# A change to a kernel

A Trainium2 kernel in Tile. Each change is traced through the code before it is run; then its result is given, and at the end why.

## The inputs

From the reference program:

~~~python
D_MODEL = 1024
BATCH = 1
SEQ = 1024
DEPTH = 1
D_CONV = D_MODEL // 2
D_POOL = D_MODEL // 2
D_SC = D_MODEL // 2
CONV_A_K = 31
SC_K = 3
POOL_WINDOWS = (2, 4, 8, 16)
N_POOL_GROUPS = len(POOL_WINDOWS)
POOL_GROUP_DIM = D_POOL // N_POOL_GROUPS
POOL_OUT_DIM = D_MODEL // N_POOL_GROUPS
MAX_WINDOW = max(POOL_WINDOWS)
N_BRANCH = 3
PROJ_SPLITS = (D_CONV, 2 * D_CONV, 2 * D_CONV + D_POOL, 2 * D_CONV + D_POOL + D_SC,
               2 * D_CONV + D_POOL + 2 * D_SC, 2 * D_CONV + D_POOL + 3 * D_SC)
D_IN_PROJ = 2 * D_CONV + D_POOL + 3 * D_SC + N_BRANCH * D_MODEL
N_MEM = 256
XATTN_HEADS = 4
XATTN_HEAD_DIM = D_MODEL // XATTN_HEADS
MOE_GROUPS = 4
EXPERTS_PER_GROUP = 4
N_EXPERTS = MOE_GROUPS * EXPERTS_PER_GROUP
EXPERT_TOP_K = 2
D_EXPERT = D_MODEL // 4
EPS = 1e-6
kernel_name = "hybrid_gated_conv_pool_shortconv_hiermoe"
~~~

The reference program's inputs, by name, type and shape:

~~~text
x: float32 [1, 1024, 1024]
mem: float32 [1, 256, 1024]
norm_mix_g: float32 [1, 1024]
w_in: float32 [1, 1024, 6144]
conv_a_w: float32 [1, 31, 512]
conv_a_b: float32 [1, 512]
ln_a_g: float32 [1, 512]
ln_a_b: float32 [1, 512]
w_a_out: float32 [1, 512, 1024]
w_pool_grp: float32 [1, 4, 128, 256]
pool_scale: float32 [1, 1024]
conv_c_w: float32 [1, 3, 512]
w_c_out: float32 [1, 512, 1024]
w_o: float32 [1, 1024, 1024]
norm_x_g: float32 [1, 1024]
norm_mem_g: float32 [1, 1024]
w_xq: float32 [1, 1024, 1024]
w_xkv: float32 [1, 1024, 2048]
w_xo: float32 [1, 1024, 1024]
norm_ffn_g: float32 [1, 1024]
w_rg: float32 [1, 1024, 4]
b_rg: float32 [1, 4]
w_re: float32 [1, 1024, 16]
b_re: float32 [1, 16]
w_e_gate: float32 [1, 16, 1024, 256]
w_e_up: float32 [1, 16, 1024, 256]
w_e_down: float32 [1, 16, 256, 1024]
norm_f_g: float32 [1024]
~~~

## The kernel

This version passes the check below. Parts that the changes do not touch are left out, as marked.

~~~python
from contextlib import ExitStack
import concourse.bass as bass
import concourse.tile as tile
from concourse import mybir
from concourse.bass import ds
from concourse.masks import make_identity
from concourse._compat import with_exitstack
F32 = mybir.dt.float32
F32R = mybir.dt.float32r
BF16 = mybir.dt.bfloat16
I32 = mybir.dt.int32
AF = mybir.ActivationFunctionType
OP = mybir.AluOpType
AX = mybir.AxisListType
PSUM = bass.MemoryType.PSUM
DRAM = bass.MemoryType.DRAM
P = 128
D = 1024
S = 1024
KD = D // P
NT = S // P
NMEM = 256
NH = 4
NE = 16
TAPS = 31
PADA = TAPS - 1
PADP = 16
EPS = 1e-6
BIG = 1e30
NBLK = S // P
ORDER = [0, 4, 8, 12, 1, 5, 9, 13, 2, 6, 10, 14, 3, 7, 11, 15]
NF = 14
NB_MORE = NF * (NBLK - 2) + (NE - NF) * NBLK
CW = {}
# ... lines 35 to 39 left out
NCOL = _off
class Split:
    def __init__(self, hi, lo):
        self.hi = hi
        self.lo = lo
    def __getitem__(self, i):
        return Split(self.hi[i], self.lo[i])
def mm3(nc, outs, lhs, rhs, first, last):
    for o, r in zip(outs, rhs):
        nc.tensor.matmul(o, lhsT=lhs.hi, rhs=r.hi, start=first, stop=False)
    for o, r in zip(outs, rhs):
        nc.tensor.matmul(o, lhsT=lhs.hi, rhs=r.lo, start=False, stop=False)
    for o, r in zip(outs, rhs):
        nc.tensor.matmul(o, lhsT=lhs.lo, rhs=r.hi, start=False, stop=last)
class Stream:
    def __init__(self, nc, raw_pool, raw_tag, rings, items, queue):
        self.nc = nc
        self.raws_of = lambda i: (raw_pool, raw_tag, 3)
        self.units_of = lambda i: (nc.scalar, nc.vector)
        self.rings = rings
        self.rings_of = lambda i: self.rings[i % len(self.rings)]
        self.items = items
        self.queue = queue
        self.raw = {}
        self.got = {}
        self.n_dma = 0
        self.n_split = 0
    def load_to(self, n):
        n = min(n, len(self.items))
        while self.n_dma < n:
# ... lines 70 to 72 left out
            if isinstance(r, tuple):
                pool, tag, nb = r
                r = pool.tile([P, D], F32, tag=tag, bufs=nb, name=f"raw{i}")
# ... lines 76 to 79 left out
    def split_to(self, n):
        n = min(n, len(self.items))
        self.load_to(n)
        nc = self.nc
        while self.n_split < n:
            i = self.n_split
            pool, th, tl, nb = self.rings_of(i)
            hi = pool.tile([P, D], F32R, tag=th, bufs=nb, name=f"wh{i}")
            lo = pool.tile([P, D], F32R, tag=tl, bufs=nb, name=f"wl{i}")
            raw = self.raw.pop(i)
            w = raw.shape[1]
            hi = hi[:, :w]
            lo = lo[:, :w]
            g = self.items[i][1]
            if g is None:
                e_hi, e_lo = self.units_of(i)
                if e_hi is nc.scalar:
                    e_hi.copy(hi, raw)
                else:
                    e_hi.tensor_copy(hi, raw)
                e_lo.tensor_tensor(lo, raw, hi.bitcast(F32), op=OP.subtract)
            else:
                nc.scalar.activation(hi, raw, AF.Copy, scale=g)
                nc.vector.scalar_tensor_tensor(lo, raw, g, hi.bitcast(F32), op0=OP.mult, op1=OP.subtract)
            self.got[i] = Split(hi, lo)
            self.n_split += 1
    def get(self, i):
        self.split_to(i + 1)
        return self.got[i]
@with_exitstack
def kernel_body(ctx: ExitStack, tc: tile.TileContext, x, mem, rows, cols, w_in, w_ac,
# ... lines 111 to 114 left out
    dram = ctx.enter_context(tc.tile_pool(name="dram", bufs=1, space=DRAM))
    kv_d = dram.tile([4, P, D], F32, name="kv_d")
    x1_d = dram.tile([S, D], F32, name="x1_d")
    t_d = dram.tile([S + P, D], F32, name="t_d")
    x2_d = dram.tile([S + P, D], F32, name="x2_d")
    blk_d = dram.tile([NB_MORE * P + P, 2], I32, name="blk_d")
    row_d = dram.tile([NB_MORE * P, 6], I32, name="row_d")
    const = ctx.enter_context(tc.tile_pool(name="const", bufs=1))
    psums = ctx.enter_context(ExitStack())
    acc = psums.enter_context(tc.tile_pool(name="acc", bufs=3, space=PSUM))
    sm = psums.enter_context(tc.tile_pool(name="sm", bufs=2, space=PSUM))
    small = ctx.enter_context(tc.tile_pool(name="small", bufs=2))
    minus_half = small.tile([P, 2 * NT], F32, tag="mh", bufs=1, name="minus_half")
    def acc_tile(name):
        t = acc.tile([P, D], F32, tag="acc", name=name)
        return t
    def halves(ap):
        return [ap[:, 0:512], ap[:, 512:1024]]
    ident = const.tile([P, P], F32, name="ident")
    colt = const.tile([P, NCOL + 1], F32, name="colt")
    onesm = const.tile([P, P], F32, name="onesm")
    epst = colt[:, NCOL:NCOL + 1]
    def col(name, i=0):
        c = CW[name] + i
        return colt[:, c:c + 1]
    def rstd_of(ss, name, n=1, y=None, base=EPS):
        pool = small if y is None else mo
        v = pool.tile([P, NT], F32, tag="v", bufs=2, name=f"v_{name}")[:, :n]
        if y is None:
            y = pool.tile([P, NT], F32, tag="y", bufs=2, name=f"y_{name}")[:, :n]
        pool_e.tensor_scalar(v, ss, 1.0 / D, base, op0=OP.mult, op1=OP.add)
        pool_e.tensor_tensor(y, v, minus_half[:, :n], op=OP.pow)
        return y
    def sumsq(src, junk, name):
        ss = small.tile([P, 1], F32, tag="ss", name=f"ss_{name}")
        act.activation(junk, src, AF.Square, accum_out=ss)
        return ss
    def transposes(src, name, n=8):
        ps = acc_tile(f"tr_{name}")
        for k in range(n):
            pe.transpose(ps[:, k * P:(k + 1) * P], src[:, k * P:(k + 1) * P], ident)
        return ps
    def split_into(dst, src):
        act.copy(dst.hi, src)
        dve.tensor_tensor(dst.lo, src, dst.hi.bitcast(F32), op=OP.subtract)
    def chan_of(j):
        return merged[:, :, j * P:(j + 1) * P]
    def k8(ap):
        return ap.rearrange("p (k c) -> p k c", k=8)
    mix = ExitStack()
    hpool = mix.enter_context(tc.tile_pool(name="hpool", bufs=1, reuse_waits="tile"))
    hT = Split(hpool.tile([P, KD, S], F32R, name="hTh"), hpool.tile([P, KD, S], F32R, name="hTl"))
    wpool = mix.enter_context(tc.tile_pool(name="wpool", bufs=3, reuse_waits="tile"))
    pre = ExitStack()
    pp = pre.enter_context(tc.tile_pool(name="pp", bufs=1, reuse_waits="tile"))
    memT = Split(pp.tile([P, KD, NMEM], F32R, name="memTh"), pp.tile([P, KD, NMEM], F32R, name="memTl"))
    g_mix = pp.tile([P, D], F32, name="g_mix")
    xr = {}
    def load_rows(key, src, queue):
        t = pp.tile([P, D], F32, tag="xr", bufs=5, name=f"xr_{key}")
        xr[key] = t
        queue.dma_start(t, src)
    def x_load(i):
        load_rows(i, x[i * P:(i + 1) * P, :], nc.sync)
# ... lines 179 to 194 left out
    junk = pp.tile([P, D], F32, name="junk")
# ... lines 196 to 198 left out
    def prep_square(key, b, i, n):
        if i == 0:
            sums[b] = small.tile([P, n], F32, tag="ssb", name=f"ssb{b}")
        act.activation(junk, xr[key], AF.Square, accum_out=sums[b][:, i:i + 1])
    def prep_rstd(b, n):
        rstds[b] = rstd_of(sums[b], b, n)
    def prep_scale(key, b, i, g):
        xn = pp.tile([P, D], F32, tag="xn", bufs=2, name=f"xn_{key}")
        dve.scalar_tensor_tensor(xn, xr[key], rstds[b][:, i:i + 1], g, op0=OP.mult, op1=OP.mult)
        xn_of[key] = xn
    def prep_tr(key):
        xn_of[key] = transposes(xn_of[key], key)
    def prep_ev(key, dst):
        split_into(dst, k8(xn_of.pop(key)))
# ... lines 213 to 234 left out
    rbm = pp.tile([P, NMEM], F32, name="rbm")
    diag = pp.tile([P, 2, P], F32, name="diag")
    for i in range(2):
        dve.tensor_scalar(diag[:, i, :], ident, rstds["m"][:, i:i + 1], None, op0=OP.mult)
    def mem_scale():
        ps = sm.tile([P, 512], F32, tag="sm", name="rbm_ps")
        for i in range(2):
            pe.matmul(ps[:, i * P:(i + 1) * P], lhsT=onesm, rhs=diag[:, i, :], start=True, stop=True)
        act.activation(rbm, ps[:, 0:NMEM], AF.Copy, scale=512.0)
    xplan = {}
    def at(step, f):
        xplan.setdefault(step, []).append(f)
    sq_at, rstd_at, sc_at = [0, 0, 1, 1, 4, 5, 6, 7], [1, 7], [3, 4, 5, 6, 9, 10, 11, 12]
    for t in range(NT):
        b, i = t // 4, t % 4
        at(sq_at[t], lambda t=t, b=b, i=i: prep_square(t, b, i, 4))
        if i == 3:
            at(rstd_at[b], lambda b=b: prep_rstd(b, 4))
        at(sc_at[t], lambda t=t, b=b, i=i: prep_scale(t, b, i, g_mix))
    for t in range(NT):
        at(sc_at[t] + 1, lambda t=t: (prep_tr(t), prep_ev(t, hT[:, :, t * P:(t + 1) * P])))
    for t in range(4, NT):
        at(t - 2, lambda t=t: x_load(t))
    xat = [0]
    def xstep():
        for f in xplan.pop(xat[0], []):
            f()
        xat[0] += 1
    mst_items = []
    W_ITEM = {}
    def add_item(key, ap):
        W_ITEM[key] = len(mst_items)
        mst_items.append((ap, None))
    def add_in(ct):
        add_item(("in", ct), w_in[ct])
    T_AV, T_AG, T_U, T_CX, T_CB, T_CC, T_GA, T_GP, T_GC = 0, 4, 8, 12, 16, 20, 24, 32, 40
# ... lines 271 to 291 left out
    def kv_store(c):
        if c in kv_ev:
            nc.sync.dma_start(kv_d[c // 4], kv_ev.pop(c))
    for c in range(16):
# ... lines 296 to 318 left out
        if c % 4 == 3:
            ev = pp.tile([P, D], F32, tag="ev", bufs=2, name=f"kvev{c}")
# ... lines 321 to 328 left out
    mg_pool = ctx.enter_context(tc.tile_pool(name="mg", bufs=1, side="right", reuse_waits="tile"))
    merged = mg_pool.tile([P, NT, D], F32, name="merged")
    apool = ExitStack()
    ap_ = apool.enter_context(tc.tile_pool(name="convp", bufs=1, side="right", reuse_waits="tile"))
    mp = mix.enter_context(tc.tile_pool(name="mp", bufs=1, reuse_waits="tile"))
    def tmp_tile(name, w=D):
        t = mp.tile([P, D + PADP], F32, tag="tmp", bufs=4, name=name)
        return t[:, :w]
# ... lines 337 to 339 left out
    def fill(n):
        for _ in range(n):
            if fillers:
                fillers.pop(0)()
    conv = [ap_.tile([P, S], F32, name=f"conv{i}") for i in range(4)]
    def queue_conv(i, glu):
        def tap0():
            dve.tensor_scalar(conv[i], glu[:, 0:S], col("conv_w", i * TAPS), col("conv_b", i),
                              op0=OP.mult, op1=OP.add)
        fillers.append(tap0)
        for k in range(1, TAPS):
            fillers.append(lambda k=k: dve.scalar_tensor_tensor(
                conv[i], glu[:, k:k + S], col("conv_w", i * TAPS + k), conv[i], op0=OP.mult, op1=OP.add))
# ... lines 353 to 369 left out
    def ev_sig(key):
        def f(ps):
            t = tmp_tile(f"sig{key}")
            act.activation(t, ps, AF.Sigmoid)
            sig[key] = t
        return f
    def stage_a(i):
        proj(("in", T_AG + i), ev_sig(("a", i)), 5)
        def ev(ps):
            glu = ap_.tile([P, PADA + S], F32, tag="glu", bufs=2, name=f"glu{i}")
            pool_e.memset(glu[:, 0:PADA], 0.0)
            dve.tensor_tensor(glu[:, PADA:PADA + S], ps, sig.pop(("a", i)), op=OP.mult)
            queue_conv(i, glu)
        proj(("in", T_AV + i), ev, 5)
    def stage_p(g):
        w = 2 << g
        bh = mp.tile([P, S], F32R, tag="bh", bufs=4, name=f"ph{g}")
        bl = mp.tile([P, S], F32R, tag="bl", bufs=4, name=f"pl{g}")
# ... lines 388 to 412 left out
            def mm(j=j, q=q):
                wt = mst.get(W_ITEM[("pool", g)])
                ps = acc_tile(f"psp{j}")
                mm3(nc, halves(ps), wt[:, q * P:(q + 1) * P], [pooled[:, 0:512], pooled[:, 512:1024]], True, True)
                return ps
            def ev(ps, j=j):
                dve.scalar_tensor_tensor(chan_of(j), k8(ps), col("pool_s", j), k8(sig.pop(("p", j))),
                                         op0=OP.mult, op1=OP.mult)
            steps.append((W_ITEM[("pool", g)], mm, ev, 0))
    cbr = []
    def stage_c1(i):
        loc = {}
        def ev_x(ps):
            t = tmp_tile(f"cx{i}")
            act.copy(t, ps)
            loc["x"] = t
        def ev_c(ps):
            p = tmp_tile(f"cp{i}", 2 + S)
            pool_e.memset(p[:, 0:2], 0.0)
            dve.tensor_tensor(p[:, 2:2 + S], ps, loc["x"], op=OP.mult)
            c = tmp_tile(f"cc{i}")
            dve.tensor_scalar(c, p[:, 0:S], col("conv_c", 3 * i), None, op0=OP.mult)
            for k in (1, 2):
                dve.scalar_tensor_tensor(c, p[:, k:k + S], col("conv_c", 3 * i + k), c, op0=OP.mult, op1=OP.add)
            loc["c"] = c
        def ev_b(ps):
            c = loc["c"]
            dve.tensor_tensor(c, ps, c, op=OP.mult)
            b = Split(mp.tile([P, S], F32R, tag="bh", bufs=4, name=f"cbh{i}"),
                      mp.tile([P, S], F32R, tag="bl", bufs=4, name=f"cbl{i}"))
            split_into(b, c)
            cbr.append(b)
# ... lines 445 to 447 left out
    def stage_out(br, tg, j, bvec):
        proj(("in", tg + j), ev_sig((br, j)), 4)
        def mm():
            w = mst.get(W_ITEM[("out", br, j // 2)])
            ps = acc_tile(f"pso{br}_{j}")
            for k in range(4):
                c0 = ((j % 2) * 4 + k) * P
                mm3(nc, halves(ps), w[:, c0:c0 + P], [bvec[k][:, 0:512], bvec[k][:, 512:1024]], k == 0, k == 3)
            return ps
        def mm_halves():
            w = mst.get(W_ITEM[("out", br, j // 2)])
            pss = []
            for c0 in (0, 512):
                ps = sm.tile([P, 512], F32, tag="sm", name=f"pso{br}_{j}_{c0}")
                for k in range(4):
                    w0 = ((j % 2) * 4 + k) * P
                    mm3(nc, [ps], w[:, w0:w0 + P], [bvec[k][:, c0:c0 + 512]], k == 0, k == 3)
                pss.append(ps)
            return pss
        def ev_halves(pss):
            s = k8(sig.pop((br, j)))
            for h, ps in enumerate(pss):
                sh = s[:, 4 * h:4 * h + 4, :]
                mg = chan_of(j)[:, 4 * h:4 * h + 4, :]
                dve.tensor_tensor(sh, ps.rearrange("p (t c) -> p t c", t=4), sh, op=OP.mult)
                (pool_e if h else dve).tensor_tensor(mg, mg, sh, op=OP.add)
        if tg == T_GA and j == 7:
            steps.append((W_ITEM[("out", br, j // 2)], mm_halves, ev_halves, 0))
            return
        def ev(ps):
            s = sig.pop((br, j))
            dve.tensor_tensor(s, ps, s, op=OP.mult)
            dve.tensor_tensor(chan_of(j), chan_of(j), k8(s), op=OP.add)
        steps.append((W_ITEM[("out", br, j // 2)], mm, ev, 1))
    sbr = []
    def ln_queue():
        loc = {}
        def sum4(dst, srcs):
            dve.tensor_tensor(dst, srcs[0], srcs[1], op=OP.add)
            return [lambda s=s: dve.tensor_tensor(dst, dst, s, op=OP.add) for s in srcs[2:]]
        def f_sum():
            loc["t"] = tmp_tile("lnsum")
            dve.tensor_tensor(loc["t"], conv[0], conv[1], op=OP.add)
        def f_add(i):
            dve.tensor_tensor(loc["t"], loc["t"], conv[i], op=OP.add)
        def f_red(h, name):
            ps = sm.tile([P, 512], F32, tag="sm", name=f"{name}{h}")
            pe.matmul(ps, lhsT=onesm, rhs=loc["t"][:, h * 512:(h + 1) * 512], start=True, stop=True)
            loc[name, h] = ps
        def f_cen(i, h):
            sl = conv[i][:, h * 512:(h + 1) * 512]
            dve.tensor_tensor(sl, sl, loc["mean", h], op=OP.subtract)
        def f_sq(i):
            q = tmp_tile(f"lnsq{i}")
            act.activation(q, conv[i], AF.Square)
            if i == 0:
                loc["t"] = q
            else:
                dve.tensor_tensor(loc["t"], loc["t"], q, op=OP.add)
        def f_rstd(h):
            var = loc["var", h]
            if h == 0:
                loc["y"] = tmp_tile("lny")
            y = loc["y"][:, h * 512:(h + 1) * 512]
            act.activation(y, var, AF.Sqrt, bias=epst)
            dve.reciprocal(y, y)
        def f_newton(h):
            var = loc["var", h]
            if h == 0:
                loc["q"] = tmp_tile("lnq")
            y = loc["y"][:, h * 512:(h + 1) * 512]
            q = loc["q"][:, h * 512:(h + 1) * 512]
            for _ in range(2):
                dve.scalar_tensor_tensor(q, var, EPS, y, op0=OP.add, op1=OP.mult)
                dve.tensor_tensor(q, q, y, op=OP.mult)
                dve.tensor_scalar(q, q, -0.5, 1.5, op0=OP.mult, op1=OP.add)
                dve.tensor_tensor(y, y, q, op=OP.mult)
        def f_z(i):
            dve.tensor_tensor(conv[i], conv[i], loc["y"], op=OP.mult)
        def f_silu():
            for i in range(4):
                act.activation(conv[i], conv[i], AF.Silu, scale=col("ln_g", i), bias=col("ln_b", i))
        fillers.append(f_sum)
        fillers.append(lambda: f_add(2))
        fillers.append(lambda: f_add(3))
        for h in range(2):
            fillers.append(lambda h=h: f_red(h, "mean"))
        for i in range(4):
            for h in range(2):
                fillers.append(lambda i=i, h=h: f_cen(i, h))
        for i in range(4):
            fillers.append(lambda i=i: f_sq(i))
        for h in range(2):
            fillers.append(lambda h=h: f_red(h, "var"))
        fillers.append(lambda: (f_rstd(0), f_rstd(1)))
        for h in range(2):
            fillers.append(lambda h=h: f_newton(h))
        for i in range(4):
            fillers.append(lambda i=i: f_z(i))
        fillers.append(f_silu)
    for g in range(4):
        stage_a(g)
        for q in {0: (), 1: (0, 1), 2: (2, 3), 3: ()}[g]:
            stage_p(q)
    for i in range(4):
        stage_c1(i)
    ln_at = len(steps)
    for j in range(8):
        stage_out(1, T_GC, j, cbr)
    s_at = len(steps)
    for j in range(8):
        stage_out(0, T_GA, j, sbr)
    def split_s():
        fill(len(fillers))
        for i in range(4):
            b = Split(mp.tile([P, S], F32R, tag="bh", bufs=4, name=f"sh{i}"),
                      mp.tile([P, S], F32R, tag="bl", bufs=4, name=f"sl{i}"))
            split_into(b, conv[i])
            sbr.append(b)
    a_items = [(w_o[k], None) for k in range(KD)] + [(kv_d[k], None) for k in range(2)] \
        + [(w_q[k], None) for k in range(KD)] + [(kv_d[2 + k], None) for k in range(2)] \
        + [(w_xo[k], None) for k in range(KD)] + [(w_e[e, q], None) for e in range(NE) for q in range(6)]
    for n, (wi, mm, ev, nf) in enumerate(steps):
        if n == ln_at:
            fill(len(fillers))
            ln_queue()
        if n == s_at:
            split_s()
            apool.close()
            w0p = ctx.enter_context(tc.tile_pool(name="w0p", bufs=1, side="right", reuse_waits="tile"))
            ast = Stream(nc, wpool, "raw", [(w0p, "wh3", "wl3", 3)], a_items, nc.sync)
        if n in (s_at + 6, s_at + 9, s_at + 12):
            ast.split_to((n - s_at) // 3 - 1)
        if n == 2:
            for dst in (t_d, x2_d, out):
                nc.sync.dma_start(dst[S:S + P, :], zeros)
        ahead = max(s[0] for s in steps[:n + 3])
        mst.load_to(ahead + 2)
        mst.split_to(ahead + 1)
        ps = mm()
        fill(nf)
        ev(ps)
    mix.close()
    rp = ctx.enter_context(tc.tile_pool(name="rp", bufs=1, reuse_waits="tile"))
    att = ExitStack()
    xpool = att.enter_context(tc.tile_pool(name="xpool", bufs=1, reuse_waits="tile"))
    sml = att.enter_context(tc.tile_pool(name="sml", bufs=2, reuse_waits="tile"))
    atp = att.enter_context(tc.tile_pool(name="atp", bufs=1, reuse_waits="tile"))
    pool_e.memset(atp.tile([P, 64], F32, name="shift"), 0.0)
    ringp = ctx.enter_context(tc.tile_pool(name="ringp", bufs=1, side="right", reuse_waits="tile"))
    NB = 9
    ring_a = (w0p, "wh3", "wl3", 3)
    ring_b = (ringp, "wh9", "wl9", NB)
    I_KT, I_WQ, I_VT, I_XO, EW = 8, 10, 18, 20, 28
    def rings_of(i):
        if i < EW:
            return ring_a if i < 3 else ring_b
        return ring_b if (i - EW) % 10 < NB else (w0p, "wl3", "wl3", 3)
    ast.rings_of = rings_of
    N_RAW3 = 7
    def raws_of(i):
        n = i - EW
        if n < 8:
            return ringp, "raw2", 4
        if n < 11:
            return merged[:, n - 8, :]
        return raw_of_ring(i)
    def raw_of_ring(i):
        q = (i - EW - 11) % (7 + N_RAW3)
        if q < 3:
            return w0p, "wh3", 3
        return (ringp, "raw2", 4) if q < 7 else (mo, "raw3", N_RAW3)
    ast.raws_of = raws_of
    def units_of(i):
        if i in (EW + 4, EW + 5, EW + 7) or (I_WQ <= i < EW and i % 2):
            return act, pool_e
        return act, dve
    ast.units_of = units_of
    def ring_tile(i, name):
        pool, th, tl, nb = ring_a if i < 3 else ring_b
        return Split(pool.tile([P, D], F32R, tag=th, bufs=nb, name=f"{name}h{i}"),
                     pool.tile([P, D], F32R, tag=tl, bufs=nb, name=f"{name}l{i}"))
    grow = xpool.tile([P, D], F32, name="grow")
    w_rt = xpool.tile([P, KD, 20], F32, name="w_rt")
    b_rt = xpool.tile([P, 20], F32, name="b_rt")
    iota256 = xpool.tile([P, 256], F32, name="iota256")
    desc = xpool.tile([P, NE], F32, name="desc")
    trif = xpool.tile([P, P], F32, name="trif")
    tri = xpool.tile([P, P], BF16, name="tri")
    tokp = rp.tile([P, 2, NT], F32, name="tokp")
    tokr = rp.tile([P, 2, NT, 3], F32, name="tokr")
    ones = rp.tile([P, P], BF16, name="ones")
    oneh = xpool.tile([P, 2, NT, 2 * P], BF16, name="oneh")
    w12 = rp.tile([P, 2, NT], F32, name="w12")
    lg = rp.tile([P, NT, 20], F32, name="lg")
    s1 = rp.tile([P, NT, NE], F32, name="s1")
    s2 = rp.tile([P, NT, NE], F32, name="s2")
    gs = rp.tile([P, NT, 4], F32, name="gs")
    gm = rp.tile([P, NT], F32, name="gm")
    m1 = rp.tile([P, NT], F32, name="m1")
    m2 = rp.tile([P, NT], F32, name="m2")
    r12 = rp.tile([P, 2, NT], F32, name="r12")
    msum = rp.tile([P, NE], BF16, name="msum")
    idxf = rp.tile([P, 2, NE], F32, name="idxf")
    toki = rp.tile([P, 2, NE], I32, name="toki")
    wslot = rp.tile([P, 2, NE], F32, name="wslot")
    cnti = rp.tile([P, NE + 4], I32, name="cnti")
    cntf = rp.tile([P, NE + 4], F32, name="cntf")
    res = {}
    def res_load(g, src):
        t = atp.tile([P, D], F32, tag="res", bufs=3, name=f"res{g}")
        nc.sync.dma_start(t, src[(g % NT) * P:(g % NT + 1) * P, :])
        res[g] = t
    def routing_loads():
        nc.sync.dma_start(grow, rows[1:2, :].to_broadcast([P, D]))
        nc.sync.dma_start(w_rt, w_r)
        nc.sync.dma_start(b_rt, b_r.to_broadcast([P, 20]))
        small_int = dict(allow_small_or_imprecise_dtypes=True)
        pool_e.iota(iota256, pattern=[[1, 256]], base=0, channel_multiplier=0, **small_int)
        pool_e.iota(desc, pattern=[[-1, NE]], base=NE, channel_multiplier=0, **small_int)
        pool_e.iota(tokp[:, 0, :], pattern=[[0, NT]], base=0, channel_multiplier=1, **small_int)
        pool_e.iota(tokp[:, 1, :], pattern=[[P, NT]], base=0, channel_multiplier=0, **small_int)
        pool_e.iota(idxf, pattern=[[0, 2], [0, NE]], base=S, channel_multiplier=1, **small_int)
        for k in range(2):
            pool_e.iota(tokr[:, k, :, 1:3], pattern=[[P, NT], [P, 2]], base=-S, channel_multiplier=0, **small_int)
        pool_e.iota(trif, pattern=[[1, P]], base=0, channel_multiplier=-1, **small_int)
    def routing_consts():
        for k in range(KD):
            dve.tensor_scalar(w_rt[:, k, :], w_rt[:, k, :], col("gf", k), None, op0=OP.mult)
        dve.tensor_scalar(tri, trif, 0.0, None, op0=OP.is_gt)
        dve.memset(ones, 1.0)
        dve.memset(msum, 0.0)
    def row_tile(name):
        t = atp.tile([P, D], F32, tag="xn", bufs=3, name=name)
        return t
    def act_split(name):
        return Split(atp.tile([P, KD, P], F32R, tag="ah", bufs=2, name=f"ah{name}"),
                     atp.tile([P, KD, P], F32R, tag="al", bufs=2, name=f"al{name}"))
    def slot(t):
        return k8(merged[:, t, :])
    live = {}
    def post_norm(ps, g, dst, key):
        r = res[g]
        dve.tensor_tensor(r, ps, r, op=OP.add)
        t = g % NT
        nc.sync.dma_start(dst[t * P:(t + 1) * P, :], r)
        xn = row_tile(f"xn{key}{t}")
        return r, xn, sumsq(r, xn, f"{key}{t}")
    def w_norm(t):
        x1, xn, ss = live.pop(("x1", t))
        dve.tensor_scalar(xn, x1, rstd_of(ss, f"w{t}"), None, op0=OP.mult)
        live["w", t] = xn
    def post_w(ps, t):
        live["x1", t] = post_norm(ps, t, x1_d, "w")
    def tr_back(key, t):
        ps = transposes(live.pop((key, t)), f"{key}{t}")
        act.copy(slot(t), k8(ps))
    def post_s(ps, t):
        sc = 1.0 / 16.0
        mx = sml.tile([P, NH], F32, tag="mx", name=f"mx{t}")
        sums = sml.tile([P, NH], F32, tag="sums", name=f"sums{t}")
        pr = row_tile(f"pr{t}")
        dve.tensor_reduce(mx, ps.rearrange("p (h m) -> p h m", h=NH), axis=AX.X, op=OP.max)
        dve.tensor_scalar(mx, mx, -sc, None, op0=OP.mult)
        for h in range(NH):
            sl = slice(h * NMEM, (h + 1) * NMEM)
            act.activation(pr[:, sl], ps[:, sl], AF.Exp, scale=sc, bias=mx[:, h:h + 1],
                           accum_out=sums[:, h:h + 1])
        live["e", t] = pr, sums
    def s_norm(t):
        pr, sums = live.pop(("e", t))
        dve.reciprocal(sums, sums)
        for h in range(NH):
            sl = slice(h * NMEM, (h + 1) * NMEM)
            dve.tensor_scalar(pr[:, sl], pr[:, sl], sums[:, h:h + 1], None, op0=OP.mult)
        live["s", t] = pr
    def post_v(ps, t):
        x2, xn, ss = post_norm(ps, 16 + t, x2_d, "v")
        r = rstd_of(ss, f"v{t}")
        live["v", t] = r
        live["x2", t] = x2, xn, r
    def v_norm(t):
        x2, xn, r = live.pop(("x2", t))
        dve.scalar_tensor_tensor(xn, x2, r, grow, op0=OP.mult, op1=OP.mult)
        nc.sync.dma_start(t_d[t * P:(t + 1) * P, :], xn)
    def first_max(vals, n, sel, mx, name):
        q = sml.tile([P, NE], F32, tag="fm", name=f"fm_{name}")
        qm = sml.tile([P, 1], F32, tag="fmm", name=f"fmm_{name}")
        dve.tensor_reduce(mx, vals, axis=AX.X, op=OP.max)
        dve.scalar_tensor_tensor(q[:, :n], vals, mx, desc[:, :n], op0=OP.is_equal, op1=OP.mult)
        dve.tensor_reduce(qm, q[:, :n], axis=AX.X, op=OP.max)
        dve.tensor_scalar(sel, q[:, :n], qm, None, op0=OP.is_equal)
    def v_tr(t):
        ps = transposes(res[16 + t], f"v{t}")
        tT = row_tile(f"tT{t}")
        act.copy(tT, ps)
        live["vt", t] = tT
    def logits(pr, tT, ks):
        for k in ks:
            pe.matmul(pr[:, 0:20], lhsT=tT[:, k * P:(k + 1) * P], rhs=w_rt[:, k, :], start=k == 0, stop=k == KD - 1)
    def v_logits(t):
        pr = sm.tile([P, 512], F32, tag="sm", name=f"rt{t}")
        logits(pr, live.pop(("vt", t)), range(KD))
        v_choice(t, pr)
    def v_choice(t, pr):
        dve.scalar_tensor_tensor(lg[:, t, :], pr[:, 0:20], live.pop(("v", t)), b_rt, op0=OP.mult, op1=OP.add)
        gsel = sml.tile([P, 4], F32, tag="gsel", name=f"gsel{t}")
        first_max(lg[:, t, 0:4], 4, gs[:, t, :], gm[:, t:t + 1], f"g{t}")
        dve.tensor_scalar(gsel, gs[:, t, :], -1.0, BIG, op0=OP.add, op1=OP.mult)
        ml = sml.tile([P, 4, 4], F32, tag="ml", name=f"ml{t}")
# ... lines 758 to 763 left out
        both = sml.tile([P, NE], BF16, tag="both", name=f"both{t}")
        dve.tensor_tensor(both, s1[:, t, :], s2[:, t, :], op=OP.add)
        live["both", t] = both
    def v_rank(t):
        both = live.pop(("both", t))
        prk = sm.tile([P, 512], F32, tag="sm", name=f"rk{t}")
# ... lines 770 to 772 left out
        junk = sml.tile([P, NE], F32, tag="junk", name=f"junk{t}")
        si = []
        for k, s in ((0, s1), (1, s2)):
            dve.scalar_tensor_tensor(junk, s[:, t, :], 1.0, prk[:, 0:NE], op0=OP.mult, op1=OP.mult,
                                     accum_out=r12[:, k, t:t + 1])
        for k in range(2):
            dve.tensor_scalar(tokr[:, k, t, 0:1], r12[:, k, t:t + 1], -1.0, tokp[:, 0, t:t + 1], op0=OP.mult, op1=OP.add)
        for k in range(2):
            dve.tensor_scalar(oneh[:, k, t, :], iota256, r12[:, k, t:t + 1], None, op0=OP.is_equal)
        for k, s in ((0, s1), (1, s2)):
            si.append(sml.tile([P, 3, NE], BF16, tag=f"si{k}", name=f"si{k}_{t}"))
            dve.tensor_tensor(si[k], s[:, t:t + 1, :].to_broadcast([P, 3, NE]),
                              tokr[:, k, t, :, None].to_broadcast([P, 3, NE]), op=OP.mult)
        live["tok", t] = si
    def v_slots(t):
        si = live.pop(("tok", t))
        pi = sm.tile([P, 512], F32, tag="sm", name=f"pi{t}")
        for b in range(2):
            for k in range(2):
                for c in (0, 1 + b):
                    pe.matmul(pi[:, b * NE:(b + 1) * NE], lhsT=oneh[:, k, t, b * P:(b + 1) * P], rhs=si[k][:, c, :],
                              start=k == 0 and c == 0, stop=k == 1 and c > 0)
        flat = idxf.rearrange("p b e -> p (b e)")
        dst = toki.rearrange("p b e -> p (b e)") if t == NT - 1 else flat
        dve.tensor_tensor(dst, flat, pi[:, 0:2 * NE], op=OP.add)
    def act_split_of(t, parts=1):
        a = act_split(f"t{t}")
        n = KD // parts
        for i in range(parts):
            split_into(a[:, i * n:(i + 1) * n, :], slot(t)[:, i * n:(i + 1) * n, :])
        return a
    state = {"a": None}
    def gemm(name, t, w, mid):
        a = state["a"]
        ps = acc_tile(f"{name}{t}")
        if t + 1 < NT:
            state["a"] = act_split_of(t + 1)
        for k in range(KD):
            mm3(nc, halves(ps), a[:, k, :], halves(w[k]), k == 0, k == KD - 1)
            for f in mid.get((t, k), []):
                f()
        return ps
    res_load(0, x)
    res_load(1, x)
    state["a"] = act_split_of(0, 2)
    ast.split_to(8)
    w = [ast.get(k) for k in range(KD)]
    mid = {(t, 7): [lambda t=t: tr_back("w", t - 1)] for t in range(1, NT)}
    for t in range(NT):
        ps = gemm("w", t, w, mid)
        if t < 6:
            res_load(t + 2, x)
        if 1 <= t <= 4:
            ast.split_to(8 + t)
        ast.load_to(min(8 + t + 4, 15))
        post_w(ps, t)
        if t < NT - 1:
            w_norm(t)
    kT = [ast.get(I_KT), ast.get(I_KT + 1)]
    wa = []
    for i in range(KD):
        wq = ast.get(I_WQ + i)
        ps = acc_tile(f"A{i}")
        for h in range(NH):
            for c in range(2):
                f = 2 * h + c
                mm3(nc, [ps[:, h * NMEM:(h + 1) * NMEM]], wq[:, f * P:(f + 1) * P],
                    [kT[f // 4][:, (f % 4) * NMEM:(f % 4 + 1) * NMEM]], c == 0, c == 1)
        if i == 7:
            tr_back("w", 7)
        ast.split_to(I_WQ + min(i + 2, KD - 1) + 1)
        a = ring_tile(i, "A")
        act.activation(a.hi, ps, AF.Copy, scale=col("gx", i))
        dve.scalar_tensor_tensor(a.lo, ps, col("gx", i), a.hi.bitcast(F32), op0=OP.mult, op1=OP.subtract)
        wa.append(a)
        if i == 5:
            w_norm(7)
        if i == KD - 2:
            state["a"] = act_split_of(0)
    ast.split_to(I_VT)
    mid = {(t, 7): [lambda t=t: tr_back("s", t - 1)] for t in range(1, NT)}
    for t in range(NT):
        ps = gemm("s", t, wa, mid)
        if t == 0:
            routing_loads()
        if t == 1:
            routing_consts()
        if 2 <= t <= 5:
            ast.split_to(I_VT + t - 1)
        ast.load_to(min(I_VT + t + 3, I_XO + 5))
        if t >= 6:
            res_load(10 + t, x1_d)
        if t < NT - 1:
            post_s(ps, t)
            s_norm(t)
    vT = [ast.get(I_VT), ast.get(I_VT + 1)]
    wv = []
    ps_s = ps
    for j in range(KD):
        h, mt = divmod(j, 2)
        wx = [ast.get(I_XO + 2 * h), ast.get(I_XO + 2 * h + 1)]
        ps = acc_tile(f"VW{j}")
        for c in range(2):
            f = 2 * h + c
            m0 = (f % 4) * NMEM + mt * P
            mm3(nc, halves(ps), vT[f // 4][:, m0:m0 + P], halves(wx[c]), c == 0, c == 1)
        if j == 5:
            tr_back("s", 7)
        if j % 2 == 0:
            ast.split_to(min(I_XO + 2 * h + 4, EW))
        if j == 0:
            post_s(ps_s, 7)
        b = ring_tile(j, "B")
        split_into(b, ps)
        wv.append(b)
        if j == 1:
            s_norm(7)
        if j == KD - 2:
            state["a"] = act_split_of(0)
    mid = {}
    T7 = NT - 1
    for t in range(T7):
        for key, f in (((t + 1, 1), v_tr), ((t + 1, 3), v_logits), ((t + 1, 6), v_norm), ((t + 2, 0), v_rank), ((t + 2, 5), v_slots)):
            mid.setdefault(key, []).append(lambda t=t, f=f: f(t))
    for t in range(T7):
        ps = gemm("v", t, wv, mid)
        if t < 6:
            res_load(16 + t + 2, x1_d)
        if t < 4:
            ast.split_to(EW + t + 1)
            ast.load_to(EW + t + 5)
        else:
            ast.load_to(EW + 2 * t)
        post_v(ps, t)
    a = state["a"]
    x2 = res[16 + T7]
    xn = row_tile("xnv7")
    xgr, tT7 = merged[:, 7, :], merged[:, 6, :]
    ss = small.tile([P, 1], F32, tag="ss", name="ss_v7a")
    ss2 = small.tile([P, 1], F32, tag="ss", name="ss_v7b")
    ph = [acc_tile(f"v7_{h}")[:, 0:512] for h in range(2)]
    seven = {}
    def cols(h):
        return slice(h * 512, (h + 1) * 512)
    def add_half(h):
        dve.tensor_tensor(x2[:, cols(h)], ph[h], x2[:, cols(h)], op=OP.add)
        act.activation(xn[:, cols(h)], x2[:, cols(h)], AF.Square, accum_out=(ss, ss2)[h])
        (dve if h else pool_e).tensor_tensor(xgr[:, cols(h)], x2[:, cols(h)], grow[:, cols(h)], op=OP.mult)
    def tr_half(h):
        if not h:
            seven["tr"] = acc_tile("tr_v7")
        for k in range(4 * h, 4 * h + 4):
            pe.transpose(seven["tr"][:, k * P:(k + 1) * P], x2[:, k * P:(k + 1) * P], ident)
        act.copy(tT7[:, cols(h)], seven["tr"][:, cols(h)])
    steps = {0: [lambda: v_rank(5)], 2: [lambda: v_tr(6)], 5: [lambda: v_logits(6)], 8: [lambda: add_half(0)],
             9: [lambda: v_slots(5)], 11: [lambda: v_rank(6), lambda: v_norm(6)], 13: [lambda: tr_half(0)]}
    for h in range(2):
        for k in range(KD):
            mm3(nc, [ph[h]], a[:, k, :], [wv[k][:, cols(h)]], k == 0, k == KD - 1)
            for f in steps.get(8 * h + k, []):
                f()
    ast.load_to(EW + 2 * T7)
    add_half(1)
    nc.sync.dma_start(x2_d[T7 * P:, :][0:P, :], x2)
    pool_e.tensor_scalar(ss, ss, 1.0 / D, EPS, op0=OP.mult, op1=OP.add)
    rstd7 = rstd_of(ss2, "v7", base=ss)
    rt7 = sm.tile([P, 512], F32, tag="sm", name="rt7")
    logits(rt7, tT7, range(4))
    tr_half(1)
    v_slots(6)
    act.activation(xn, xgr, AF.Copy, scale=rstd7)
    act.dma_start(t_d[T7 * P:S, :], xn)
    logits(rt7, tT7, range(4, 8))
    live["v", T7] = rstd7
    v_choice(T7, rt7)
    v_rank(7)
    v_slots(7)
    ET = mybir.EngineType
    CALC = [ET.PE, ET.Activation, ET.DVE]
    CALC_P = CALC + [ET.Pool]
    pc = sm.tile([P, 512], F32, tag="sm", name="pc")
    pe.matmul(pc[:, 0:NE], lhsT=ones, rhs=msum, start=True, stop=True)
    SLOTS = {"y": (0, 1, 2), "f": (0, 1, 2)}
    mslots = {"y": 0, "f": 0}
    x_free, x_slot = [3, 4, 5, 6, 7], {}
    def mslot(kind):
        i = SLOTS[kind][mslots[kind] % len(SLOTS[kind])]
        mslots[kind] += 1
        return merged[:, i, :]
    xg = {}
    def tok_of_slot(e, b):
        return toki[:, b, ORDER[e]:ORDER[e] + 1]
    def w_of_slot(e, b):
        return wslot[:, b, ORDER[e]:ORDER[e] + 1]
    def count_of(e, engines):
        return nc.values_load(cnti[0:1, ORDER[e]:ORDER[e] + 1], engines=engines, min_val=0, max_val=S)
    def by_rows(e, b, move):
        idx = tok_of_slot(e, b)
        if b == 0:
            move(P, idx)
            return
        with tc.If(count_of(e, [ET.Pool]) > P + P // 2) as cmp:
            move(P, idx)
        with cmp.Else():
            move(P // 2, idx[0:P // 2])
    def gather_rows(dst, src, e, b):
        by_rows(e, b, lambda n, idx: pool_e.indirect_dma_start(
            out=dst[0:n], out_offset=None, in_=src[:, :], in_offset=bass.IndirectOffsetOnAxis(ap=idx, axis=0)))
    def add_rows(ys, idx):
        pool_e.indirect_dma_start(out=x2_d[:, :], out_offset=bass.IndirectOffsetOnAxis(ap=idx, axis=0),
                                  in_=ys, in_offset=None, compute_op=OP.add)
    def gather(e, b):
        x_slot[e, b] = x_free.pop(0)
        xg[e, b] = merged[:, x_slot[e, b], :]
        gather_rows(xg[e, b], t_d, e, b)
    def gathered_used(e, b):
        x_free.append(x_slot[e, b])
    gather(0, 0)
    dve.tensor_copy(cntf[:, 0:NE], pc[:, 0:NE])
    dve.tensor_reduce(cntf[:, NE:NE + 1], cntf[:, 0:NE], axis=AX.X, op=OP.max)
    dve.memset(cntf[:, NE + 1:], 0.0)
    dve.tensor_copy(cnti, cntf)
    def gather_second(e):
        with tc.If(count_of(e, [ET.Pool]) > P):
            gather(e, 1)
    gather_second(0)
    gather(1, 0)
    gather_second(1)
    def x_tr(src, ps):
        for k in range(KD):
            pe.transpose(ps[k // 4][:, k % 4 * P:(k % 4 + 1) * P], src[:, k * P:(k + 1) * P], ident)
    def x_split(ps, dst):
        for h in range(2):
            split_into(dst[h], ps[h].rearrange("p (k c) -> p k c", k=4))
    def x_in(src, ps, dst):
        x_tr(src, ps)
        x_split(ps, dst)
    def gate_up(xs, w, ps):
        for h in range(2):
            for x, y in (("hi", "hi"), ("hi", "lo"), ("lo", "hi")):
                for k in range(4):
                    c0 = (k % 2) * 512
                    pe.matmul(ps, lhsT=getattr(xs[h], x)[:, k, :], rhs=getattr(w[2 * h + k // 2], y)[:, c0:c0 + 512],
                              start=(h, k, x, y) == (0, 0, "hi", "hi"), stop=(h, k, x) == (1, 3, "lo"))
        return ps
    wfull = xpool.tile([P, 2, NT, NE], F32, name="wfull")
    wpart = xpool.tile([P, 2, NT, 3, NE], BF16, name="wpart")
    gv = xpool.tile([P, NT], F32, name="gv")
    e4 = xpool.tile([P, NT, 4], F32, name="e4")
    dve.tensor_tensor(e4, lg[:, :, 0:4], gm[:, :, None].to_broadcast([P, NT, 4]), op=OP.subtract)
    act.activation(e4, e4, AF.Exp)
    dve.tensor_tensor(m2, m2, m1, op=OP.subtract)
    act.activation(m2, m2, AF.Exp)
    act.activation(cntf[:, NE + 1:NE + 2], cntf[:, NE + 1:NE + 2], AF.Silu)
    dve.tensor_reduce(gv, e4, axis=AX.X, op=OP.add)
    dve.tensor_scalar(m1, m2, 1.0, None, op0=OP.add)
    dve.tensor_tensor(gv, gv, m1, op=OP.mult)
    dve.reciprocal(w12[:, 0, :], gv)
    dve.tensor_tensor(w12[:, 1, :], w12[:, 0, :], m2, op=OP.mult)
    for k, s in ((0, s1), (1, s2)):
        dve.tensor_tensor(wfull[:, k], s, w12[:, k, :, None].to_broadcast([P, NT, NE]), op=OP.mult)
    for c in range(3):
        dve.tensor_copy(wpart[:, :, :, c, :], wfull)
        if c < 2:
            dve.tensor_tensor(wfull, wfull, wpart[:, :, :, c, :], op=OP.subtract)
    ast.split_to(EW + 6)
    xp = act_split("x0")
    xs0 = [xp[:, 4 * h:4 * h + 4, :] for h in range(2)]
    pxe = [acc_tile(f"xe0_{h}")[:, 0:512] for h in range(2)]
    warm = sm.tile([P, 512], F32, tag="sm", name="warm")
    for _ in range(8):
        pe.matmul(warm, lhsT=ones, rhs=oneh[:, 0, 0:2, :].rearrange("p t s -> p (t s)"), start=True, stop=True)
    x_tr(xg[0, 0], pxe)
    gathered_used(0, 0)
    pw = sm.tile([P, 512], F32, tag="sm", name="pw")
    for b in range(2):
        o = pw[:, b * 3 * NE:(b + 1) * 3 * NE]
        for k in range(2):
            for t in range(NT):
                pe.matmul(o, lhsT=oneh[:, k, t, b * P:(b + 1) * P],
                          rhs=wpart[:, k, t].rearrange("p c e -> p (c e)"),
                          start=k == 0 and t == 0, stop=k == 1 and t == NT - 1)
    x_split(pxe, xs0)
    pw3 = pw[:, 0:6 * NE].rearrange("p (b c e) -> p b c e", b=2, c=3)
    dve.tensor_copy(wslot, pw3[:, :, 0, :])
    dve.tensor_tensor(wslot, wslot, pw3[:, :, 1, :], op=OP.add)
    dve.tensor_tensor(wslot, wslot, pw3[:, :, 2, :], op=OP.add)
    ast.split_to(EW + 10)
    ast.load_to(EW + 18)
    w = [ast.get(EW + q) for q in range(6)]
    gu0 = gate_up(xs0, w, acc_tile("gu0")[:, 0:512])
    att.close()
    mo = ctx.enter_context(tc.tile_pool(name="mo", bufs=1, reuse_waits="tile"))
    def xs_tile(name):
        return [Split(mo.tile([P, 4, P], F32R, tag=f"xh{h}", bufs=2, name=f"xh{h}_{name}"),
                      mo.tile([P, 4, P], F32R, tag=f"xl{h}", bufs=2, name=f"xl{h}_{name}")) for h in range(2)]
    def act_of(ps, name):
        sg = mo.tile([P, 256], F32, tag="sg", bufs=2, name=f"sg{name}")
        act.activation(sg, ps[:, 0:256], AF.Silu)
        dve.tensor_tensor(sg, sg, ps[:, 256:512], op=OP.mult)
        return sg
    def gate_up_out(e, ps):
        if e == 0:
            gather(2, 0)
            gather_second(2)
            return act_of(ps, f"{e}")
        ast.split_to(EW + 6 * e + 8)
        ast.load_to(EW + 6 * e + 23)
        return act_of(ps, f"{e}")
    def next_in(e, ps):
        xs = xs_tile(f"{e + 1}")
        x_in(xg[e + 1, 0], ps, xs)
        gathered_used(e + 1, 0)
        if e + 3 <= NE - 1:
            gather(e + 3, 0)
        return xs
    ast.load_to(EW + 23)
    sg = gate_up_out(0, gu0)
    xs1 = xs_tile("0b")
    xs0 = next_in(0, [sm.tile([P, 512], F32, tag="sm", name=f"xe1_{h}") for h in range(2)])
    psums.close()
    bank = ctx.enter_context(tc.tile_pool(name="bank", bufs=1, space=PSUM))
    def bank_tile(name, tag="bank"):
        t = bank.tile([P, 512], F32, tag=tag, bufs={"bank": 4, "at": 2, "y": 2}[tag], name=name)
        return t
    def bank_pair(name, tag="bank"):
        return [bank_tile(f"{name}_{h}", tag) for h in range(2)]
    def act_tiles(name):
        return (bank_tile(f"at{name}", "at"),
                Split(mo.tile([P, 2 * P], F32R, tag="aTh", bufs=3, name=f"aTh{name}"),
                      mo.tile([P, 2 * P], F32R, tag="aTl", bufs=3, name=f"aTl{name}")))
    def act_tr(sg, ps, aT):
        for f in range(2):
            pe.transpose(ps[:, f * P:(f + 1) * P], sg[:, f * P:(f + 1) * P], ident)
        split_into(aT, ps[:, 0:2 * P])
    def down(ps, aT, w, h, fs=(0, 1)):
        for f in fs:
            mm3(nc, [ps[h]], aT[:, f * P:(f + 1) * P],
                [w[4 + f][:, h * 512:(h + 1) * 512]], f == 0, f == 1)
    def y_out(ps, e, b):
        ys = mslot("y")
        for h in range(2):
            yh = ys[:, h * 512:(h + 1) * 512]
            if h == 1:
                dve.tensor_scalar(yh, ps[h], w_of_slot(e, b), None, op0=OP.mult)
            else:
                act.activation(yh, ps[h], AF.Copy, scale=w_of_slot(e, b))
        by_rows(e, b, lambda n, idx: add_rows(ys[0:n], idx))
    grow2 = mo.tile([P, D], F32, name="grow2")
    fjunk = mo.tile([P, D], BF16, name="fjunk")
    pa, aT = act_tiles("0")
    nsum = mo.tile([P, NT], F32, name="nsum")
    nrstd = mo.tile([P, NT], F32, name="nrstd")
    fsum = mo.tile([P, NE - NF, 2, 2], F32, name="fsum")
    frstd = mo.tile([P, NE - NF, 2], F32, name="frstd")
    N_ITEMS = EW + 6 * NE
    nat, fin = {}, {}
    def norm_load(t):
        pool, tag, nb = raw_of_ring(N_ITEMS + t)
        nat[t] = pool.tile([P, D], F32, tag=tag, bufs=nb, name=f"nat{t}")
        nc.sync.dma_start(nat[t], x2_d[t * P:(t + 1) * P, :])
    def norm_squares(*ts):
        for t in ts:
            act.activation(fjunk, nat[t], AF.Square, accum_out=nsum[:, t:t + 1])
    def norm_rstd(t0, t1):
        rstd_of(nsum[:, t0:t1], f"n{t0}", t1 - t0, nrstd[:, t0:t1])
    def norm_scale(*ts):
        for t in ts:
            r = nrstd[:, t:t + 1]
            dve.scalar_tensor_tensor(nat[t], nat[t], r, grow2, op0=OP.mult, op1=OP.mult)
            nc.sync.dma_start(out[t * P:(t + 1) * P, :], nat[t])
    def rows_in(e, b):
        t = mslot("f")
        gather_rows(t, x2_d, e, b)
        fin[e, b] = t
    def rows_out(dst, e, b):
        by_rows(e, b, lambda n, idx: pool_e.indirect_dma_start(
            out=dst[:, :], out_offset=bass.IndirectOffsetOnAxis(ap=idx, axis=0), in_=fin[e, b][0:n], in_offset=None))
    def final_add(ps, e, b):
        for h in range(2):
            f = fin[e, b][:, h * 512:(h + 1) * 512]
            dve.scalar_tensor_tensor(f, ps[h], w_of_slot(e, b), f, op0=OP.mult, op1=OP.add)
    def final_squares(e, b):
        for h in range(2):
            f = fin[e, b][:, h * 512:(h + 1) * 512]
            act.activation(fjunk[:, 0:512], f, AF.Square, accum_out=fsum[:, e - NF, b, h:h + 1])
    def final_rstd(e, b):
        ss = fsum[:, e - NF, b]
        pool_e.tensor_scalar(ss[:, 0:1], ss[:, 0:1], 1.0 / D, EPS, op0=OP.mult, op1=OP.add)
        rstd_of(ss[:, 1:2], f"f{e}_{b}", 1, frstd[:, e - NF, b:b + 1], base=ss[:, 0:1])
    def final_scale(e, b):
        f = fin[e, b]
        dve.scalar_tensor_tensor(f, f, frstd[:, e - NF, b:b + 1], grow2, op0=OP.mult, op1=OP.mult)
    def put(ps, e, b):
        if e < NF:
            y_out(ps, e, b)
        else:
            final_add(ps, e, b)
            if b and e < E2:
                final_squares(e, b)
                final_rstd(e, b)
                final_scale(e, b)
    E1, E2 = NF, NE - 1
    def hook(e, place):
        for f in HOOKS.get((e - NE, place), []):
            f()
    def first_rows_out():
        with tc.If(count_of(E1, [ET.Pool]) > P):
            rows_out(out, E1, 1)
        rows_out(out, E1, 0)
    HOOKS = {
        (-2, "end"): [lambda: rows_in(E2, 0)],
        (-1, "act"): [lambda: norm_squares(0, 1), lambda: norm_rstd(0, 2), lambda: norm_squares(2, 3), lambda: norm_rstd(2, 4)],
        (-1, "put"): [lambda: norm_scale(0, 1, 2), lambda: norm_squares(4)],
        (-1, "gate"): [lambda: norm_squares(5), lambda: norm_rstd(4, 6), lambda: norm_scale(3), lambda: norm_squares(6)],
        (-1, "act1"): [lambda: norm_squares(7), lambda: norm_rstd(6, 8), lambda: final_squares(E1, 0), lambda: final_rstd(E1, 0),
                       lambda: norm_scale(4, 5, 6, 7), lambda: final_scale(E1, 0), first_rows_out],
        (-1, "put0"): [lambda: final_squares(E2, 0), lambda: final_rstd(E2, 0)],
        (-1, "late"): [lambda: final_scale(E2, 0), lambda: rows_out(out, E2, 0)],
    }
    last = None
    for e in range(NE):
        own, end = e in (NF - 1, E2), e == E2
        w = [ast.get(EW + 6 * e + q) for q in range(6)]
        if e:
            sg = gate_up_out(e, gate_up(xs0, w, bank_tile(f"gu{e}", "bank" if e > 1 else "y")))
            xs1 = xs0
            if not end:
                xs0 = next_in(e, bank_pair(f"xe{e + 1}"))
        if e == NF - 3:
            nc.sync.dma_start(grow2, rows[2:3, :].to_broadcast([P, D]))
        hook(e, "pre")
        yps = bank_pair(f"y{e}", "y") if last else None
        if e:
            pa, aT = act_tiles(f"{e}")
        with tc.If(count_of(e, CALC_P + [ET.SP] if end else CALC_P) > P) as cmp:
# ... lines 1209 to 1214 left out
            hook(e, "act")
            if last and own:
                down(yps, *last, 0, (1,))
                down(yps, *last, 1)
                put(yps, e - 1, 0)
            hook(e, "put")
            gu1 = gate_up(xs1, w, bank_tile(f"gub{e}"))
            sg1 = act_of(gu1, f"b{e}")
            hook(e, "gate")
            if last and not own:
                down(yps, *last, 0, (1,))
                down(yps, *last, 1, (0,))
# ... lines 1227 to 1235 left out
            hook(e, "put0")
            if last and not own:
                down(yps, *last, 1, (1,))
                put(yps, e - 1, 0)
# ... lines 1240 to 1270 left out
        if e == NF - 1:
            SLOTS["f"] += (x_slot[e, 1],)
        ast.split_to(EW + 6 * e + 12)
        ast.load_to(EW + 6 * e + 26)
        if e == NF - 1:
            rows_in(E1, 0)
# ... lines 1277 to 1280 left out
    with tc.If(nc.values_load(cnti[0:1, NE:NE + 1], min_val=0, max_val=S) > 2 * P):
        oxs = xs_tile("o")
        oraw = [merged[:, q, :] for q in range(7)]
        ow = [Split(ringp.tile([P, D], F32R, tag="wh9", bufs=NB, name=f"owh{q}"),
                    ringp.tile([P, D], F32R, tag="wl9", bufs=NB, name=f"owl{q}")) for q in range(6)]
        bt = mo.tile([P, 2], I32, name="bt")
        bw = mo.tile([P, 6], I32, name="bw")
# ... lines 1288 to 1332 left out
        with tc.For_i(0, NB_MORE * P, P) as r:
# ... lines 1334 to 1336 left out
            with tc.If(rv < S):
# ... lines 1338 to 1344 left out
                x_in(oraw[0], bank_pair("xo"), oxs)
                sgo = act_of(gate_up(oxs, ow, bank_tile("guo")), "o")
                pao, aTo = act_tiles("o")
                act_tr(sgo, pao, aTo)
# ... lines 1349 to 1359 left out
_ARGS = ["x", "mem", "rows", "cols", "w_in", "w_ac", "w_pool", "w_o", "w_q", "w_kv", "w_xo", "w_r", "b_r", "w_e"]
# ... lines 1361 to 1363 left out
    def col_tiles(w, k):
        return w.reshape(k, P, w.shape[1] // P, P).transpose(2, 1, 0, 3).reshape(-1, P, k * P)
    def chan(w, n):
        return w.reshape(n, P).T
    def taps(w):
        return w.T.reshape(-1, P, w.shape[0]).transpose(1, 0, 2).reshape(P, -1)
# ... lines 1370 to 1395 left out
def kernel(**inputs):
# ... lines 1397 to 1401 left out
    for name, a in _layout(inputs).items():
        arrays[f"in_{name}_dram"] = a
        args.append(nc.dram_tensor(f"in_{name}_dram", a.shape, mybir.dt.from_np(a.dtype), kind="ExternalInput").ap())
    args.append(nc.dram_tensor("out_0_dram", (S + P, D), F32, kind="ExternalOutput").ap())
# ... lines 1406 to 1410 left out
~~~

## The check

Each version is built for the chip and then run in the instruction-level simulator with its race detector on. The run must end, and the outputs must be finite and agree with the reference within bounds. A version can fail by a data race, a semaphore race, a deadlock, NaN or inf, wrong values, a read of memory that it has not written, or a refusal by the build. The simulator fills memory that was never written with NaN and refuses most reads of bytes that still belong to an earlier tile. Tile gives a tile its slot at its first write; tiles of one tag take their slots in the order in which the code first writes them, while other ready work may be reordered; a deadlock over slots is found when the kernel is built. The race detector takes semaphore waits and drains, with what follows from them, as order. Queue order serves between TensorE's matmuls and transposes, except in the row-tile case below; on another engine it does not order a compute instruction's write after an earlier compute instruction's read, whatever the distance. It also counts as data races, when nothing orders them, two engines on one PSUM bank and 32-partition quadrant, reads included; two matmuls from different row tiles of one tiling mode into one bank and quadrant; and two Pool instructions in which different Q7 cores both read or both write the same 16 partitions, the cores being counted from each operand's start partition. A wait on an engine's compute instruction covers its earlier compute instructions. Most reads of SBUF or PSUM bytes last written under another tensor's name are refused, padding included.

## Change 1, to the kernel above

~~~diff
--- before.py
+++ after.py
@@ -619,7 +619,7 @@
         return (ringp, "raw2", 4) if q < 7 else (mo, "raw3", N_RAW3)
     ast.raws_of = raws_of
     def units_of(i):
-        if i in (EW + 4, EW + 5, EW + 7) or (I_WQ <= i < EW and i % 2):
+        if i in (EW + 4, EW + 5, EW + 7):
             return act, pool_e
         return act, dve
     ast.units_of = units_of
@@ -878,10 +878,10 @@
             mm3(nc, halves(ps), vT[f // 4][:, m0:m0 + P], halves(wx[c]), c == 0, c == 1)
         if j == 5:
             tr_back("s", 7)
+        if j == 0:
+            post_s(ps_s, 7)
         if j % 2 == 0:
             ast.split_to(min(I_XO + 2 * h + 4, EW))
-        if j == 0:
-            post_s(ps_s, 7)
         b = ring_tile(j, "B")
         split_into(b, ps)
         wv.append(b)
@@ -1093,12 +1093,13 @@
     psums.close()
     bank = ctx.enter_context(tc.tile_pool(name="bank", bufs=1, space=PSUM))
     def bank_tile(name, tag="bank"):
-        t = bank.tile([P, 512], F32, tag=tag, bufs={"bank": 4, "at": 2, "y": 2}[tag], name=name)
+        t = bank.tile([P, 512], F32, tag=tag, bufs={"bank": 5, "at": 1, "y": 2}[tag], name=name)
         return t
     def bank_pair(name, tag="bank"):
         return [bank_tile(f"{name}_{h}", tag) for h in range(2)]
+    at_all = bank_tile("at", "at")
     def act_tiles(name):
-        return (bank_tile(f"at{name}", "at"),
+        return (at_all,
                 Split(mo.tile([P, 2 * P], F32R, tag="aTh", bufs=3, name=f"aTh{name}"),
                       mo.tile([P, 2 * P], F32R, tag="aTl", bufs=3, name=f"aTl{name}")))
     def act_tr(sg, ps, aT):
~~~

### Trace

1. The diff, hunk by hunk.
 - `units_of`: odd items from 11 to 17 (`I_WQ <= i < EW and i % 2` also took 19 to 27) put their `lo` subtraction on `dve` instead of `pool_e`. Buffers: raw tile, `wh9`/`wl9` halves, all SBUF.
 - VW loop: `post_s(ps_s, 7)` is issued before `ast.split_to(...)` at j = 0. Touches an `acc` tile, `sml` tiles, one `xn` tile.
 - `bank_tile`: tag `bank` goes from 4 to 5 slots, `at` from 2 to 1, `y` stays 2.
 - `at_all = bank_tile("at", "at")` is made once, and every `act_tiles` call returns it in place of a fresh PSUM tile.

2. Is the moved subtraction legal on VectorE? The line is `e_lo.tensor_tensor(lo, raw, hi.bitcast(F32), op=OP.subtract)`. Both inputs are SBUF tiles with 128 partitions starting at partition 0, so no different-quadrant hazard arises. Even items already give VectorE the same shapes and dtypes. `hi` comes from `e_hi.copy(hi, raw)` on ScalarE, and Tile tracks that read after write. The arithmetic is one fp32 subtract either way.

3. Can the change of engine close a slot cycle? In `split_to` the tiles are still first written in the order of i. At A's i = 0, `ast.split_to(13)` writes item 12; items 3 to 11 fill the nine `ring_b` slots, and items 3 to 7 were last read by the w gemm, earlier in the code. At i = 4, item 16 is written: of the earlier tiles kT (two), items 14 and 15 and A3 can be needed, while items 10 to 13 were consumed by matmuls already written. At i = 7 the bound is 18 and nothing new is split. Every release lies earlier in the code than the write that needs it, whichever engine performs it.

4. Does moving `post_s` upset a tag order? `post_s` first writes `mx`, `sums` and `pr` (tag `xn`, three slots). `split_to(24)` at j = 0 writes `wh9`/`wl9` and raw tiles, none of which share those tags. The order inside each tag is therefore unchanged. `pr7` needs the slot of `pr4`, which `tr_back("s", 4)` released in gemm t = 5. The accumulator `ps_s` was complete before the VW loop, and its readers now merely come sooner. `s_norm(7)` at j = 1 and `tr_back("s", 7)` at j = 5 still follow. This closes.

5. Do the PSUM banks fit? A [128, 512] fp32 tile is 2048 bytes, one bank. 5 + 1 + 2 = 8 banks, the whole of PSUM and the same total as 4 + 2 + 2. `psums.close()` comes before the pool opens, as earlier. An extra `bank` slot only lets `gu`, `xe` and `gub` tiles start sooner.

6. Is `at_all` overwritten while an older transpose is still being read? `act_tr` writes `ps[:, 0:128]` and `ps[:, 128:256]` by TensorE, then `split_into(aT, ps[:, 0:2 * P])` reads them: `act.copy(dst.hi, src)` first, then the VectorE subtract, which needs `dst.hi` and so follows the copy. The next `act_tr` writes the same tile, so Tile records write-after-read against both readers and TensorE waits. First trip: e = 0 in block 0, with no earlier reader. Middle trip, e = 7: the transposes of the second block wait for the first block's subtract. Last, e = 15: the same. The matmuls of `down` read `aT` from SBUF, never `pa`, so nothing needs an old `at` value after the split.

7. Can two engines meet on that bank? ScalarE and VectorE reads are chained through `dst.hi`; TensorE is held by the tracked dependencies within the one tensor. The Trainium skill's PSUM page makes any two engines in one bank and quadrant an error, and these edges keep them apart.

8. Does one tile that is never replaced deadlock? `at` has one slot and one tile, so no later tile of that tag waits for it. Bytes read are always freshly written under the same name by the two transposes just before, all 256 columns. Lines 1209 to 1270 are partly left out; the printed `act_tr` pairs write and read in one call.

9. Does the overflow loop break? `act_tiles("o")` returns `at_all` inside `tc.For_i`. `act_tr(sgo, pao, aTo)` writes it before reading it on each trip, and the back edge is a full barrier by default. `merged` is likewise made outside and used inside.

10. Weighing: no fault is found. The riskiest access is the next block's transpose into `at_all`, closed by Tile's write-after-read edge on the readers in `split_into(aT, ps[:, 0:2 * P])`. The cost is lost overlap. The forecast is that the version passes.

Verdict before the run: it passes the check (chance of passing: 88 in 100).

### Result

The version passed the check. It also gave the right result on a Trainium2 chip.

## Why change 1 passed

A near version deadlocked:

~~~text
DeadlockException: Deadlock detected!
Tile atb0_7737 (needed by I-7740, InstMatmult from kernel.py::1106) is waiting for a slot of tag 'at' of pool 'bank' (bufs=1); all of that tag's slots are held by at0_7670.
If the tiles on a line above must be live at the same time, raise bufs= for their tag or give some of them another tag.
  line 1406, in kernel: with tile.TileContext(nc) as tc:
~~~

From that version to this one:

~~~diff
--- before.py
+++ after.py
@@ -1098,6 +1098,7 @@
     def bank_pair(name, tag="bank"):
         return [bank_tile(f"{name}_{h}", tag) for h in range(2)]
+    at_all = bank_tile("at", "at")
     def act_tiles(name):
-        return (bank_tile(f"at{name}", "at"),
+        return (at_all,
                 Split(mo.tile([P, 2 * P], F32R, tag="aTh", bufs=3, name=f"aTh{name}"),
                       mo.tile([P, 2 * P], F32R, tag="aTl", bufs=3, name=f"aTl{name}")))
~~~

The likeliest place to break was the `at` tag cut to one slot. In the near version every `act_tiles` call made a new tile. Its message says `atb0_7737`, needed by an `InstMatmult`, waits for the `at` slot (bufs=1), which `at0_7670` holds. `at0` comes from `pa, aT = act_tiles("0")`, before `with tc.If(count_of(...) > P)`. Likely `atb0` is the second block's tile and `at0` has an accessor that must come later or in the other arm, so its release cannot come first; the lines that would show it are left out.

`at_all = bank_tile("at", "at")` removes the contest: one tile, one slot, no later tile of that tag. The rule, from the message, is that a new tile waits until its tag's slot is released. Reusing one tile asks only for ordered accesses, which Tile tracks by the code's order.

The data stay right because `act_tr` writes all 256 columns and then `split_into(aT, ps[:, 0:2 * P])` copies them to SBUF within the same call, and `down` reads `aT`. Banks are 5 + 1 + 2 = 8, as 4 + 2 + 2 was.

The trace in hindsight. Step 8 decided it: one slot and one tile leave nothing to wait for; step 6 closed the overwriting. Three steps are false in a detail. Step 5, "only lets `gu`, `xe` and `gub` tiles start sooner"; `bank_pair("xo")` and `bank_tile("guo")` take the `bank` tag too, while the tile named `gu1` (e = 1) takes `y`. Step 4 has `split_to(24)` write raw tiles, but `ast.load_to(min(I_VT + t + 3, I_XO + 5))` had already loaded 25 items by t = 7, so it writes only `wh9`/`wl9` tiles. Step 3 lists item 14 as still needed at i = 4, though its matmuls are written before that `split_to(17)`; neither slip changes the conclusion. The eight banks recount correctly, as do items 12, 16 and 17 and `split_to(24)`. Steps 6 and 8 rested partly on left-out block lines, as step 8 said. The pass in the check settles the doubts about slot cycles, since a deadlock over slots is found when the kernel is built; whether the overflow loop of step 9 was entered is not shown.

To carry over. When a tag is cut to one slot, check whether every use shares one tile or each makes its own, and for one shared tile check that each value is copied out before the next write.
